# A change to a kernel

A Trainium2 kernel in raw Bass. Each change is traced through the code before it is run; then its result is given, and at the end why.

## The inputs

From the reference program:

~~~python
D_MODEL = 1024
BATCH = 1
SEQ = 512
DEPTH = 2
CHUNK = 64
N_A_LAYERS = DEPTH // 2
N_B_LAYERS = DEPTH - N_A_LAYERS
A_HEADS = 8
A_KEY_DIM = 128
A_VAL_DIM = D_MODEL // A_HEADS
A_FORGET_DIM = A_HEADS * A_KEY_DIM
A_IN_DIM = 2 * A_FORGET_DIM + 2 * D_MODEL
B_HEADS = 16
B_HEAD_DIM = D_MODEL // B_HEADS
B_DIM = B_HEADS * B_HEAD_DIM
B_PAST_CHUNKS = 8
B_BAND = (B_PAST_CHUNKS + 1) * CHUNK
REL_CLIP = 256
N_REL = REL_CLIP + CHUNK
FFN_DIM = -(-8 * D_MODEL // (3 * 256)) * 256
NORM_EPS = 1e-6
N_MOD = 6
MASK_VALUE = -1e30
MIN_FORGET = 1e-30
DEPTH_2 = 1
D_INNER = D_MODEL
M_WIDTH = D_INNER // 2
M_HEADS = 4
M_HEAD_DIM = M_WIDTH // M_HEADS
H_WIDTH = D_INNER - M_WIDTH
H_GROUPS = 8
HYENA_ORDER = 2
N_DIR = 2
CHUNK_2 = 128
FILTER_EMB = 33
FILTER_HIDDEN = 64
N_SIN = 3
DECAY_TARGET = 1e-2
FAST_DECAY_PCT = 0.3
SLOW_DECAY_PCT = 1.5
D_FF = 4 * D_MODEL
N_GATE = 2 * N_DIR * M_HEADS
EPS = 1e-6
OFF_MQ = 0
OFF_MK = OFF_MQ + M_WIDTH
OFF_HV = OFF_MK + M_WIDTH
def setup_inputs(seed=0):
    out = dict(first_inputs(seed))
    for name, value in second_inputs(seed + 1).items():
        if name != "x":
            out[name + "_2"] = value
    return out
def setup_inputs(seed=0):
    import zlib
    import numpy as np
    out = dict(_drawn_inputs(seed))
    spreads = {}
    factors = {'norm_mix': 6.774,
     'norm_ffn': 4.657,
     'a_out_norm': 7.838,
     'kv_norm': 8.0,
     'b_rel_bias': 2.927}
    for name, (base, spread) in spreads.items():
        noise = np.random.default_rng([zlib.crc32(name.encode()), seed]).standard_normal(out[name].shape)
        drawn = base * np.exp(spread * noise) if base else spread * noise
        out[name] = __import__('jax').numpy.asarray(drawn.astype(out[name].dtype))
    for name, factor in factors.items():
        out[name] = (out[name] * factor).astype(out[name].dtype)
    return out
~~~

## The kernel

This version passes the check below. Parts that the changes do not touch are left out, as marked.

~~~python
import itertools
import math
from contextlib import ExitStack
import concourse.bass as bass
from concourse import mybir
F32 = mybir.dt.float32
F32R = mybir.dt.float32r
I8 = mybir.dt.int8
ALU = mybir.AluOpType
ACT = mybir.ActivationFunctionType
AX = mybir.AxisListType
P = 128
SEQ = 512
D = 1024
KC = D // P
TB = SEQ // P
# ... lines 17 to 23 left out
M_HEADS = 4
HW = 512
D_FF = 4 * D
FH = 64
FE = 33
# ... lines 29 to 39 left out
VEC = {}
_at = 0
for _n, _w in VEC_ORDER:
    VEC[_n] = (_at, _at + _w)
    _at += _w
NVEC = _at
FFN_CH = FFN // P
MLP_CH = D_FF // P
FFN_G = FFN_CH // 2
MLP_G = MLP_CH // 2
M_DIRECT = 8
# ... lines 51 to 56 stand in the diff
    def w(label, n, mods=0):
        for i in range(n):
            s.append(("W", label, i))
            s.extend([("M",)] * mods)
# ... lines 61 to 69 stand in the diff
    left = [32]
    def ffn(layer):
# ... lines 72 to 103 left out
HEAD_START = [16, 35, 46, 58, 70, 90, 101, 114, 125]
def plan_heads():
    at = {}
    for h in range(A_HEADS):
        first, gap = HEAD_START[h], HEAD_START[h + 1] - HEAD_START[h]
# ... lines 109 to 135 left out
MOD_POINTS = [(M_DIRECT, 2), (M_POOLED, 5), (24, 6), (52, 13), (NM, NVMOD)]
# ... lines 137 to 143 left out
def plan_outputs():
    first, ready, frees, used = {}, [], [], {}
    places, before, last = [], [], {}
    count = {"act": 0, "dve": 0}
    events = [0]
    def out(label, n, who, share=1, slots=(), banks=None):
        first.setdefault(label, len(ready))
        for i in range(n):
            if i % share == 0:
                count[who] += 1
            frees.append((who, count[who]))
            places.append(banks[i % len(banks)] if banks else len(places) % 4)
            before.append(last.get(places[-1]))
            last[places[-1]] = len(places) - 1
            events[0] += 1
            ready.append(events[0])
            if slots and (i + 1) % (n // len(slots)) == 0:
                used[W_AT[slots[(i + 1) // (n // len(slots)) - 1]]] = events[0]
    def part(slot):
# ... lines 163 to 171 stand in the diff
    for label, i in A_SLOTS:
        if label == "p0":
# ... lines 174 to 216 left out
FIRST, READY, FREES, USED, PLACE, BEFORE = plan_outputs()
# ... lines 218 to 231 left out
NG = 4
MRING = 6
MLP_SUM = 5
FROM_NORM = {"mix0": 0, "ffn0": 8, "kv": 16, "mix1": 24, "ffn1": 32}
def build(nc, A, stop=None):
    hi_ring, raw_ring = 2, 3
    ctx = ExitStack()
    with ctx:
        def sb(name, shape, dt=F32):
            return ctx.enter_context(nc.sbuf_tensor(name, shape, dt))
        def sem(name):
            return ctx.enter_context(nc.semaphore(name))
# ... lines 244 to 249 left out
        g_hi = sb("g_hi", [P, NG, SEQ], F32R)
        g_lo = sb("g_lo", [P, NG, SEQ], F32R)
        H = sb("H", [P, KC, SEQ])
        vec = sb("vec", [P, NVEC])
# ... lines 254 to 267 left out
        scr = sb("scr", [P, 8, SEQ])
# ... lines 269 to 277 left out
        class Arena:
            def __init__(self, at=0):
                self.at = at
            def __call__(self, words):
                a = self.at
                self.at += words
                assert self.at <= pool_words, self.at
                return pool[:, a:a + words]
        def view(ap, *dims):
# ... lines 287 to 294 stand in the diff
        f_a = view(ar(4 * SEQ), 4, SEQ)
# ... lines 296 to 307 stand in the diff
        a_v = view(ar(TB * D), TB, D)
        a_y = view(ar(KC * SEQ), KC, SEQ)
        a_gate = view(ar(4 * SEQ), 4, SEQ)
        a_q = view(ar(2 * SEQ), 2, SEQ)
        a_k = view(ar(2 * SEQ), 2, SEQ)
# ... lines 313 to 317 left out
        ar = Arena()
# ... lines 319 to 321 left out
        ar = Arena()
# ... lines 323 to 333 left out
        ar = Arena()
# ... lines 335 to 357 left out
        ar = Arena(M_HEADS * SEQ)
# ... lines 359 to 365 left out
        spec_dram = nc.dram_tensor("spectra", (2, 2, TB, P, HW), F32).ap()
# ... lines 367 to 369 left out
        mod_sum, mod_col, acol_done = sem("mod_sum"), sem("mod_col"), sem("acol_done")
        product = sem("product")
        free = {"act": sem("out_free_act"), "dve": sem("out_free_dve")}
        gfree = {"act": sem("gram_free_act"), "dve": sem("gram_free_dve")}
        gram_ready = sem("gram_ready")
        vec_in, filt_in, x_in, mask_in, rel_in0, rel_in1, m_in = (
            sem(x) for x in ("vec_in", "filt_in", "x_in", "mask_in", "rel_in0", "rel_in1", "m_in"))
        rel_in = [rel_in0, rel_in1]
        rel_ready, mask_ready, taps_in = sem("rel_ready"), sem("mask_ready"), sem("taps_in")
        w4_in, row_done, row_out = sem("w4_in"), sem("row_done"), sem("row_out")
        const_ready = sem("const_ready")
        cact_ready, lb_d, lb_e, lb_ready = sem("cact_ready"), sem("lb_d"), sem("lb_e"), sem("lb_ready")
        h_upd, sq_done, sq_add = sem("h_upd"), sem("sq_done"), sem("sq_add")
        n_col, n_root, n_diag, n_bc = (sem(x) for x in ("n_col", "n_root", "n_diag", "n_bc"))
        u_t, u_h, u_l = sem("u_t"), sem("u_h"), sem("u_l")
# ... lines 385 to 392 stand in the diff
            sem(x) for x in ("at_s", "at_sc", "at_mx", "at_e", "at_p", "at_tr", "at_pt", "at_v"))
        cv_y, cv_q, tr_done, tr_ev = (sem(x) for x in ("cv_y", "cv_q", "tr_done", "tr_ev"))
        ml_sum = sem("ml_sum")
        mg_q, mg_e, mg_l, mg_rows, mg_tr, mg_cc, mg_em = (
            sem(x) for x in ("mg_q", "mg_e", "mg_l", "mg_rows", "mg_tr", "mg_cc", "mg_em"))
        ml_mb, ml_a, ml_w, ml_m, ml_s, ml_p, ml_num, ml_nev, ml_den, ml_rd, ml_bc, ml_h, ml_sq, ml_bf = (
            sem(x) for x in ("ml_mb", "ml_a", "ml_w", "ml_m", "ml_s", "ml_p", "ml_num", "ml_nev", "ml_den", "ml_rd",
                             "ml_bc", "ml_h", "ml_sq", "ml_bf"))
        ml_g = sem("ml_g")
        ml_col, ml_root, ml_diag, ml_nbc, ml_y = (sem(x) for x in ("ml_col", "ml_root", "ml_diag", "ml_nbc", "ml_y"))
        sp_in = [sem("sp_in0"), sem("sp_in1")]
        hy_y, hy_sq, hy_rs, hy_rt, hy_n, hy_tr, hy_yf = (
            sem(x) for x in ("hy_y", "hy_sq", "hy_rs", "hy_rt", "hy_n", "hy_tr", "hy_yf"))
        out_done = sem("out_done")
        p_col, p_mean, p_sq = (sem(x) for x in ("p_col", "p_mean", "p_sq"))
# ... lines 408 to 410 left out
        def vcol(name, i=0):
            return vec[:, VEC[name][0] + i:VEC[name][0] + i + 1]
# ... lines 413 to 418 left out
        def free_of(n):
            who, value = FREES[n]
            return free[who], value
# ... lines 422 to 431 left out
        def finished(name, c):
            first = {"ffn0": "wo0", "kv": f"fo0_{FFN_G - 1}", "ffn1": "wo1", "final": f"fo1_{FFN_G - 1}", "post2": "wo2",
# ... lines 434 to 445 left out
        def o_ready(pc):
            return (g_l, G_O + pc + 1) if pc < 4 else (u_l, U_O + pc - 3)
        def left_half(ap, m):
            return ap.rearrange("p (n two m) -> p n two m", two=2, m=m)[:, :, 0, :]
        def right_half(ap, m):
            return ap.rearrange("p (n two m) -> p n two m", two=2, m=m)[:, :, 1, :]
# ... lines 452 to 460 stand in the diff
                if s >= raw_ring:
                    kind, n = where[s - raw_ring]
                    if kind == "W":
                        sp.wait_ge(lo_done, n + 1)
                    elif n < M_ROWS:
                        sp.wait_ge(row_done, n + 1)
                    else:
                        sp.wait_ge(*summed(n))
                if item[0] == "W":
                    src = A["wts"][W_SOURCE[w]]
                    where.append(("W", w))
                    w += 1
                else:
                    src = A["wts"][M_SOURCE + m]
# ... lines 475 to 482 left out
        def _(pl):
            links = [0]
            def link(ins):
                ins.then_inc(plink, 1)
                links[0] += 1
                pl.wait_ge(plink, links[0])
            def sum_mods():
                pl.wait_ge(u_l, U_FFN0 + KC)
                for m in range(M_POOLED, NM):
                    s = M_STREAM[m]
                    src = raw[s % raw_ring]
# ... lines 494 to 497 left out
                    link(pl.tensor_tensor(src[:, 0:512], src[:, 0:512], src[:, 512:1024], ALU.add))
                    if m >= MRING:
                        pl.wait_ge(mod_sum, m - MRING + 1)
                    pl.tensor_tensor(macc[:, m % MRING, :], src[:, 0:256], src[:, 256:512], ALU.add).then_inc(m_pooled, 1)
            pl.memset(zcol[:, 0:1], 0.0).then_inc(const_ready, 1)
# ... lines 503 to 514 stand in the diff
            pl.wait_ge(u_l, U_MIX1 + KC)
            for h in range(B_HEADS):
                if h >= 4:
                    pl.wait_ge(at_sc, pair_event(h - 4, TB - 1) + 1)
                pl.dma_start(b_T[:, h % 4, :], A["rel"][h]).then_inc(rel_in[h % 2], 16)
# ... lines 520 to 524 left out
            pl.dma_start(m_tri, A["tri"]).then_inc(m_in, 16)
            pl.dma_start(m_sel[0:M_HEADS, :, :], A["sel"]).then_inc(m_in, 16)
# ... lines 527 to 567 left out
        def _(pe):
            events = [0]
            def three(out, lh, ll, rh, rl, start, stop):
                pe.matmul(out, lh, rh, start=start, stop=False, skip_group_check=True)
                pe.matmul(out, lh, rl, start=False, stop=False, skip_group_check=True)
                return pe.matmul(out, ll, rh, start=False, stop=stop, skip_group_check=True)
            def complete(mm, n=None, slot=None):
                mm.then_inc(product, 1)
                events[0] += 1
                assert n is None or READY[n] == events[0], (n, READY[n], events[0])
                assert slot is None or USED[slot] == events[0], (slot, USED[slot], events[0])
            def claim(n):
                if BEFORE[n] is not None:
                    pe.wait_ge(*free_of(BEFORE[n]))
                return bank[PLACE[n]]
# ... lines 583 to 599 left out
            def row_mod(m):
                s = M_STREAM[m]
                src = raw[s % raw_ring]
                pe.wait_ge(cact_ready, 1)
                pe.wait_ge(raw_in[s % raw_ring], 16 * (s // raw_ring + 1))
                for k in range(KC):
                    mm = pe.matmul(bank[6][0:1, 256 * m:256 * (m + 1)], cact[:, k:k + 1], src[:, k * 256:(k + 1) * 256],
                                   start=(m == 0 and k == 0), stop=(k == KC - 1), skip_group_check=True)
                mm.then_inc(row_done, 1)
# ... lines 609 to 617 left out
            def slot_std(label, i, first, count, nout=2, hook=None):
                w, hi, lo = weights(label, i)
                banks = [claim(first + j) for j in range(nout)]
# ... lines 621 to 631 left out
            def slot_tok(label, i, first, count, hook=None):
                w, hi, lo = weights(label, i)
# ... lines 634 to 648 left out
            def slot_four(label, i, first, hi_src, lo_src, ready, start=True, stop=True):
                w, hi, lo = weights(label, i)
# ... lines 651 to 664 left out
            def slot_out(label, g, first, gcount):
                w, hi, lo = weights(label, g)
# ... lines 667 to 675 left out
            def mlp_slot(g):
                w, hi, lo = weights("mi", g)
                banks = [claim(FIRST[f"mi{g}"] + j) for j in range(2)]
# ... lines 679 to 694 left out
            def norm(name):
                n = NORM[name]
                pe.wait_ge(sq_add, 8 * (MAIN[name] + 1))
                if n:
# ... lines 699 to 705 stand in the diff
                    n = 2 * i + x
# ... lines 707 to 755 stand in the diff
            for j in range(1, 5):
                sin_block(0, j, u_low, lambda k: (u_l, k + 1))
            mod_columns(2)
            mod_columns(3)
            cos_part(1, u_high, lambda k: (u_l, 4 + k + 1), W_AT[("spec", 0)])
# ... lines 761 to 857 left out
            def query_steps(i):
                w, hi, lo = weights("qq", i)
                banks = [claim(FIRST["qq"] + 2 * i + j) for j in range(2)]
# ... lines 861 to 869 left out
            def out_steps(i):
                w, hi, lo = weights("wo1", i)
                banks = [claim(FIRST["wo1"] + 2 * i + j) for j in range(2)]
# ... lines 873 to 965 left out
            for what in range(2):
                for d in range(2):
                    for j in range(TB):
                        c = (what * 8 + d * TB + j) * M_HEADS
                        rows = (gs if what == 0 else gt)[0:M_HEADS, d, j * P:(j + 1) * P]
# ... lines 971 to 973 left out
            def bound(h, d):
                b = 4 + 2 * h + d if h < 2 else 0
                pe.matmul(bank[b][:, :], m_sel[0:M_HEADS, h, :], gi[0:M_HEADS, d, :], start=True, stop=True).then_inc(ml_mb, 1)
# ... lines 977 to 992 left out
            def gate_steps():
                for h in range(M_HEADS):
                    w, hi, lo = weights("mo", h // 2)
# ... lines 996 to 1014 left out
                        fill(1)
# ... lines 1016 to 1030 stand in the diff
                        o = m_off[d][i]
                        mm = pe.matmul(bank[4 + d][:, a:z], m_v[:, i, h * P:(h + 1) * P], m_w[:, 2 * (h % 2) + d, o:o + z - a],
                                       start=(i == order[0]), stop=(i == order[-1]), skip_group_check=True)
                    mm.then_inc(ml_num, 1)
                if h + 2 < M_HEADS:
                    if h:
                        pe.wait_ge(ml_a, 2 * (h + 2))
# ... lines 1038 to 1042 left out
                else:
                    pe.wait_ge(ml_a, 4)
# ... lines 1045 to 1081 left out
            for o in (0, 1):
                for table, f in FORWARD:
                    if table == "a":
                        w, hi, lo = None, hi_c, lo_c
                    else:
                        w, hi, lo = weights("dft", 2 * o + 1)
# ... lines 1088 to 1097 left out
                first = FIRST[f"iy{o}"]
# ... lines 1099 to 1112 left out
                w, hi, lo = weights("dft", 2 * o + 2)
# ... lines 1114 to 1124 left out
            def out_slot(i):
                w, hi, lo = weights("wo2", i)
                banks = [claim(FIRST["wo2"] + 2 * i + j) for j in range(2)]
# ... lines 1128 to 1192 left out
        def _(act):
            fed = [0]
            def feed(upto):
                while fed[0] <= min(upto, NW - 1):
                    w = fed[0]
                    s = W_STREAM[w]
                    act.wait_ge(raw_in[s % raw_ring], 16 * (s // raw_ring + 1))
                    if PREV[w] is not None:
                        act.wait_ge(product, USED[PREV[w]])
                    act.activation(w_hi[RING[w]][:, :], raw[s % raw_ring][:, :], ACT.Copy).then_inc(hi_done, 1)
                    fed[0] += 1
            def ahead(label, i):
                feed(W_AT[(label, i)] + hi_ring - 1)
            def read(n):
                act.wait_ge(product, READY[n])
                return bank[PLACE[n]]
# ... lines 1209 to 1216 left out
            def root(n):
                act.wait_ge(n_col, n + 1)
                scale = 1.0 / P if 1 <= n <= A_HEADS else 1.0 / D
                act.activation(rt[:, 0:TB], bank[6][:, 0:TB], ACT.Sqrt, bias=zcol[:, 1:2], scale=scale).then_inc(n_root, 1)
            def upper_u(name, count, shift, reuse, between=None):
                fp = FROM_NORM[name]
                for c in range(KC):
                    act.wait_ge(u_t, fp + c + 1)
                    act.wait_ge(product, reuse(c))
                    act.activation(u_hi[:, c, :], tn[c % 4], ACT.Identity, bias=shift(c)).then_inc(u_h, 1)
                    if between and c % 2:
                        between(c // 2)
            def modulated(name, count, scale, shift, reuse, between=None):
                act.wait_ge(mod_col, shift + 1)
                upper_u(name, count, lambda c: mcol(shift, c), reuse, between)
            act.wait_ge(vec_in, 16)
            act.wait_ge(const_ready, 4)
# ... lines 1234 to 1246 stand in the diff
                dst = g_hi[:, t, :] if o == 0 else u_hi[:, 4 + t, :]
                act.activation(dst, tap_sum[t], ACT.Copy).then_inc(g_h if o == 0 else u_h, 1)
            def upper_dif(o, t):
                act.wait_ge(*free_of(FIRST[f"taps{o}"] + 2 * t + 1) if t else (tap_done, 2 * o + 2))
                dst = u_hi[:, t, :] if o == 0 else g_hi[:, t, :]
                act.activation(dst, tap_dif[t], ACT.Copy).then_inc(u_h if o == 0 else g_h, 1)
            half = 0
            def spectrum(o, f):
# ... lines 1255 to 1263 stand in the diff
                else:
                    act.activation(st, b[:, :], ACT.Copy, scale=2.0 / (2 * SEQ)).then_inc(spec_ev, 1)
                    half += 1
                    act.wait_ge(spec_ev, half)
# ... lines 1268 to 1306 stand in the diff
                        root(1 + h)
                    if kind == "out":
# ... lines 1309 to 1453 left out
            def middle_tap(n, c, count):
                act.wait_ge(*free_of(n))
                act.activation(cv[:, count % 2, :], cx[:, count % 2, :], ACT.Identity, bias=vcol("conv_b", c),
                               scale=vcol("conv_w", 20 + c)).then_inc(cv_y, 1)
# ... lines 1458 to 1460 left out
            for i in range(4):
                ahead("mqk", i)
                for c in (2 * i, 2 * i + 1):
                    if c >= 2:
                        act.wait_ge(cv_q, c - 1)
                    middle_tap(FIRST["mqk"] + c, c, c)
                for c in (2 * i, 2 * i + 1):
                    query_key(c)
                if i == 0:
# ... lines 1470 to 1475 stand in the diff
                    act.activation(gt[0:M_HEADS], gt[0:M_HEADS], ACT.Ln, bias=onec[0:M_HEADS, 0:1]).then_inc(mg_l, 1)
            def weights_of(h, d):
                act.wait_ge(ml_a, 2 * h + d + 1)
# ... lines 1479 to 1609 left out
        def _(dve):
            links = [0]
            def link(ins):
                ins.then_inc(vlink, 1)
                links[0] += 1
                dve.wait_ge(vlink, links[0])
            fed = [0]
            def take_mods(point):
                sums, vectors = MOD_POINTS[point]
                dve.wait_ge(mod_sum, sums)
                for e in range(MOD_POINTS[point - 1][1] if point else 0, vectors):
# ... lines 1621 to 1623 left out
                    if e in SCALES:
                        idx, gain = SCALES[e]
                        dve.wait_ge(mod_col, e + 1)
                        dve.scalar_tensor_tensor(acol[:, idx * KC:(idx + 1) * KC], modc[:, e * KC:(e + 1) * KC], 1.0, vcols(gain),
                                                 ALU.add, ALU.mult).then_inc(acol_done, 1)
                dve.wait_ge(mod_col, vectors)
            def feed(upto):
                while fed[0] <= min(upto, NW - 1):
                    w = fed[0]
                    dve.wait_ge(hi_done, w + 1)
                    dve.tensor_tensor(w_lo[RING[w]][:, :], raw[W_STREAM[w] % raw_ring][:, :], w_hi[RING[w]][:, :].bitcast(F32),
                                      ALU.subtract).then_inc(lo_done, 1)
                    fed[0] += 1
            def ahead(label, i):
                feed(W_AT[(label, i)] + hi_ring - 1)
            def read(n):
                dve.wait_ge(product, READY[n])
                return bank[PLACE[n]]
# ... lines 1642 to 1650 stand in the diff
                if c == 0:
                    if name == "mlp_pre2":
                        dve.wait_ge(n_col, NORM["post2"] + 1)
                    elif name == "mlp_post2":
                        dve.wait_ge(p_col, 1)
                    elif NORM[name]:
                        dve.wait_ge(n_col, NORM[name])
                    dve.tensor_copy(ssum, sq[0]).then_inc(sq_add, 1)
                else:
                    dve.wait_ge(sq_add, 8 * k + c)
                    dve.tensor_tensor(ssum, ssum, sq[c % 2], ALU.add).then_inc(sq_add, 1)
            def sums(name):
                for c in range(KC):
                    add_square(name, c)
# ... lines 1665 to 1673 left out
            def normalised(name, n, count, gain, shift=None):
# ... lines 1675 to 1677 left out
                def lower(c):
                    dve.wait_ge(u_h, count + c + 1)
                    hi = u_hi[:, c, :].bitcast(F32)
# ... lines 1681 to 1697 left out
            def residual(first, c, gate, before):
# ... lines 1699 to 1701 left out
                dve.scalar_tensor_tensor(H[:, c, :], b[:, :], mcol(gate, c), H[:, c, :], ALU.mult, ALU.add).then_inc(free["dve"], 1)
            def sum_mod(m, k):
                s = M_STREAM[m]
                src, acc = raw[s % raw_ring], macc[:, m % MRING, :]
                if k == 0:
# ... lines 1707 to 1710 left out
                    dve.tensor_scalar(acc, src[:, 0:256], cact[:, 0:1], None, ALU.mult).then_inc(m_step, 1)
                else:
                    dve.wait_ge(m_step, (KC - 1) * M_STEPPED.index(m) + k)
                    ins = dve.scalar_tensor_tensor(acc, src[:, k * 256:(k + 1) * 256], cact[:, k:k + 1], acc, ALU.mult, ALU.add)
                    ins.then_inc(m_hooked if k == KC - 1 else m_step, 1)
            dve.wait_ge(vec_in, 16)
            dve.wait_ge(const_ready, 4)
            dve.tensor_tensor(lbt[:, 0, :], vcols("a_lb"), vcols("a_lb"), ALU.subtract).then_inc(lb_d, 1)
            dve.wait_ge(lb_e, 1)
            link(dve.reciprocal(lbt[:, 2, :], lbt[:, 1, :]))
            link(dve.tensor_tensor(lbt[:, 3, :], lbt[:, 1, :], lbt[:, 2, :], ALU.mult))
            link(dve.tensor_tensor(lbt[:, 4, :], lbt[:, 3, :], lbt[:, 3, :], ALU.subtract))
            link(dve.tensor_scalar(lbt[:, 5, :], lbt[:, 4, :], -1.0, 1.0, ALU.mult, ALU.add))
            link(dve.tensor_scalar(lbt[:, 6, :], lbt[:, 5, :], -1.0, None, ALU.mult))
# ... lines 1725 to 1734 stand in the diff
                    link(dve.tensor_scalar(k, k, -ROUND, None, ALU.add))
# ... lines 1736 to 1788 stand in the diff
                    sum_mod(m, x)
            dve.wait_ge(mod_sum, M_ROWS)
            factors(0)
            for m in range(M_DIRECT - 2, M_DIRECT):
                for x in range(KC):
                    sum_mod(m, x)
# ... lines 1795 to 1802 stand in the diff
                lb, oml, noml = (lbt[:, x, h:h + 1] for x in (4, 5, 6))
                f, k = a_tot[:, h % 2, :], a_k[:, h % 2, :]
                dve.wait_ge(*free_of(FIRST[f"zf{h}"]))
                link(dve.tensor_scalar(f, zf, oml, lb, ALU.mult, ALU.add))
# ... lines 1807 to 1809 left out
                dve.tensor_scalar(k, zf, 1.0, noml, ALU.subtract, ALU.mult).then_inc(a_keys, 1)
# ... lines 1811 to 2027 left out
            rows = [x[0:M_HEADS] for x in (gi, gf, gt, gs)]
# ... lines 2029 to 2031 left out
            for i in range(4):
                ahead("mqk", i)
                if i:
                    for c in (2 * i, 2 * i + 1):
                        scaled_conv(FIRST["mqk"] + c, c)
                for c in (2 * i, 2 * i + 1):
                    outer_taps(FIRST["mqk"] + c, c, c)
# ... lines 2039 to 2044 stand in the diff
                        link(dve.tensor_copy(gf[0:M_HEADS, d, :], g_all[64 * d + 32:64 * d + 32 + M_HEADS, :]))
                    dve.scalar_tensor_tensor(r_t, r_f, -1.0, r_f, ALU.mult, ALU.max).then_inc(mg_q, 1)
                if i == 2:
                    dve.wait_ge(mg_l, 1)
                    link(dve.scalar_tensor_tensor(r_f, r_f, 0.0, r_t, ALU.min, ALU.subtract))
# ... lines 2050 to 2052 left out
                if i == 3:
# ... lines 2054 to 2057 left out
                    dve.tensor_tensor(r_t, r_t, r_i, ALU.add).then_inc(mg_rows, 1)
# ... lines 2059 to 2089 left out
            ahead("mo", 0)
            dve.wait_ge(mg_cc, 2)
            for h in range(M_HEADS):
# ... lines 2093 to 2098 stand in the diff
                link(dve.reciprocal(m_rd[:, 0:8], m_dd[:, 0:8]))
                for d in range(2):
# ... lines 2101 to 2105 left out
                dve.tensor_tensor(m_h[:, h, :], scr[:, 2, :], bank[6][:, :], ALU.mult)
                link(dve.tensor_tensor(scr[:, 3, :], scr[:, 3, :], bank[7][:, :], ALU.mult))
# ... lines 2108 to 2115 stand in the diff
            for h in range(M_HEADS):
                dve.wait_ge(og_done, h + 1)
                dve.tensor_tensor(m_h[:, h, :], m_h[:, h, :], m_og[:, h, :], ALU.mult).then_inc(ml_g, 1)
            for i in range(6):
# ... lines 2120 to 2137 left out
                if i == 3:
                    for k in range(4):
                        lower_g(G_Z[0] + k, h_tok[0][:, k, :])
            for o in (0, 1):
                def lower_product(f, o=o):
                    lower_u(U_Y[o] + 2 * f, f, h_t[:, 2 + 2 * (f % 2), :])
                    lower_u(U_Y[o] + 2 * f + 1, 4 + f, h_t[:, 3 + 2 * (f % 2), :])
# ... lines 2145 to 2150 stand in the diff
                    dve.wait_ge(sp_in[f % 2], 32 * (e // 2 + 1))
                    dve.wait_ge(*free_of(FIRST[f"fa{o}_{f}"]))
                    b = read(FIRST[f"fb{o}_{f}"])
# ... lines 2154 to 2160 left out
                    dve.wait_ge(*free_of(FIRST[f"fb{o}_{f}"]))
                    dve.tensor_tensor(yc, aa, bb, ALU.subtract)
                    ins = dve.tensor_tensor(ys, ab, ba, ALU.add)
                    if f == 0:
                        link(ins)
                        dve.tensor_copy(yc[0:1, :], aa[0:1, :])
# ... lines 2167 to 2173 stand in the diff
                    for h in range(M_HEADS):
                        lower_g(G_M + h, m_h[:, h, :])
                for j in range(TB):
                    x = h_tok[o + 1][:, j, :]
                    dve.tensor_tensor(x, read(FIRST[f"iy{o}"] + j)[:, :], x, ALU.mult).then_inc(free["dve"], 1)
# ... lines 2179 to 2270 left out
W_SOURCE, PACKED = [], []
# ... lines 2272 to 2276 left out
M_SOURCE = len(PACKED)
def pack(inputs):
# ... lines 2279 to 2327 left out
    def rows(w, g):
        return by_rows(w[256 * g:256 * (g + 1)], 2)
    def slot(label, i):
# ... lines 2331 to 2349 left out
        src = {"wo0": f["a_w_out"][0], "kk": kv[:, :D], "qq": f["b_w_q"][0], "wo1": f["b_w_o"][0], "mqk": w2, "mo": w2[:, 3072:],
# ... lines 2351 to 2387 left out
def kernel(**inputs):
# ... lines 2389 to 2392 left out
    arrays, A = {}, {}
    for name, a in pack(inputs).items():
        a = np.ascontiguousarray(a)
        arrays[f"in_{name}"] = a
        A[name] = nc.dram_tensor(f"in_{name}", a.shape, mybir.dt.from_np(a.dtype), kind="ExternalInput").ap()
    A["out"] = nc.dram_tensor("out", (D, SEQ), F32, kind="ExternalOutput").ap()
# ... lines 2399 to 2401 left out
~~~

## The check

Each version is built for the chip and then run in the instruction-level simulator with its race detector on. The run must end, and the outputs must be finite and agree with the reference within bounds. A version can fail by a data race, a semaphore race, a deadlock, NaN or inf, wrong values, a read of memory that it has not written, or a refusal by the build. The simulator fills memory that was never written with NaN and refuses most reads of bytes that still belong to an earlier tile. The race detector takes semaphore waits and drains, with what follows from them, as order. Queue order serves between TensorE's matmuls and transposes, except in the row-tile case below; on another engine it does not order a compute instruction's write after an earlier compute instruction's read, whatever the distance. It also counts as data races, when nothing orders them, two engines on one PSUM bank and 32-partition quadrant, reads included; two matmuls from different row tiles of one tiling mode into one bank and quadrant; and two Pool instructions in which different Q7 cores both read or both write the same 16 partitions, the cores being counted from each operand's start partition. A wait on an engine's compute instruction covers its earlier compute instructions. Most reads of SBUF or PSUM bytes last written under another tensor's name are refused, padding included.

## Change 1, to the kernel above

~~~diff
--- before.py
+++ after.py
@@ -51,6 +51,7 @@
 M_HOOKED = 12
 M_POOLED = M_DIRECT + M_HOOKED
 M_ROWS = 2
+TAP_ORDER = (1, 2, 3, 0)
 M_STEPPED = list(range(M_ROWS, M_POOLED))
 def plan_stream():
     s = []
@@ -61,9 +62,8 @@
     def one(label, i, mods=0):
         s.append(("W", label, i))
         s.extend([("M",)] * mods)
-    s.extend([("M",)] * M_ROWS)
-    one("spec", 0, 1)
-    one("spec", 1, M_DIRECT - M_ROWS - 1)
+    one("spec", 0, M_ROWS)
+    one("spec", 1, M_DIRECT - M_ROWS)
     for idx, (label, i) in enumerate(A_SLOTS):
         one(label, i, 1 if 1 <= idx <= M_HOOKED else 0)
     w("wo0", 4)
@@ -163,9 +163,9 @@
         events[0] += 1
         used[W_AT[slot]] = events[0]
     out("filt", 6, "dve")
-    out("taps0", 2 * TB, "dve", banks=(4, 5))
+    out("taps0", 2 * TB, "dve", banks=(0, 1, 2, 3))
+    out("taps1", 2 * TB, "dve", banks=(4, 5))
     out("cosp0", 4, "act", banks=(0, 1, 2, 3))
-    out("taps1", 2 * TB, "dve", banks=(4, 5))
     out("sinp0", 5, "act", banks=(0, 1, 2, 3))
     out("cosp1", 4, "act", slots=[("spec", 0)], banks=(0, 1, 2, 3))
     out("sinp1", 5, "act", slots=[("spec", 1)], banks=(0, 1, 2, 3))
@@ -287,8 +287,8 @@
             letters = "abcd"[:len(dims)]
             return ap.rearrange(f"p ({' '.join(letters)}) -> p {' '.join(letters)}", **dict(zip(letters, dims)))
         ar = Arena()
-        f_w1 = ar(FH)
-        f_w2 = view(ar(2 * FH), 2, FH)
+        f_w1 = view(ar(2 * FH), 2, FH)
+        f_w2 = view(ar(4 * FH), 2, 2, FH)
         f_w4 = ar(4 * HW)
         f_z = ar(SEQ)
         f_h = view(ar(3 * SEQ), 3, SEQ)
@@ -296,12 +296,11 @@
         f_bias = ar(2 * HW)
         win = view(ar(TB * HW), TB, HW)
         tap = view(ar(4 * HW), 4, HW)
-        spec_st = view(ar(2 * HW), 2, HW)
+        spec_st = view(ar(4 * HW), 4, HW)
         spec_ny = ar(HW)
-        f_wd = ar(2 * HW)
         tap_sum = [tap[:, t, :] for t in range(TB)]
         tap_dif = [scr[:, 2 + t, :] for t in range(TB)]
-        f_row = scr[0:1, 1, :]
+        f_row = f_z[0:1, :]
         m_row = scr[0:1, 7, :]
         masks = ar(NLEV * P)
         ar = Arena()
@@ -385,8 +384,9 @@
         g_h, g_l = sem("g_h"), sem("g_l")
         vlink, plink = sem("vlink"), sem("plink")
         f_red, f_sin, tap_done, f_ws = sem("f_red"), sem("f_sin"), sem("tap_done"), sem("f_ws")
+        f_dup = sem("f_dup")
         spec_ev = sem("spec_ev")
-        spec_out = [sem("spec_out0"), sem("spec_out1")]
+        spec_out = [sem(f"spec_out{x}") for x in range(4)]
         a_keys, a_qf, a_lvl, a_os, a_yd, a_gated = (sem(x) for x in ("a_keys", "a_qf", "a_lvl", "a_os", "a_yd", "a_gated"))
         sg_done = sem("sg_done")
         at_s, at_sc, at_mx, at_e, at_p, at_tr, at_pt, at_v = (
@@ -452,9 +452,11 @@
         @block.sync
         def _(sp):
             sp.dma_start(vec[:, :], A["vec"]).then_inc(vec_in, 16)
-            sp.dma_start(f_w1[0:FE, :], A["filt_w1"]).then_inc(filt_in, 16)
+            for x in range(2):
+                sp.dma_start(f_w1[0:FE, x, :], A["filt_w1"]).then_inc(filt_in, 16)
             sp.dma_start(f_z[0:FE, :], A["filt_z"]).then_inc(filt_in, 16)
-            sp.dma_start(f_w2[0:FH, :, :], A["filt_w23"]).then_inc(filt_in, 16)
+            for x in range(2):
+                sp.dma_start(f_w2[0:FH, :, x, :], A["filt_w23"]).then_inc(filt_in, 16)
             where = []
             w = m = 0
             for s, item in enumerate(STREAM):
@@ -503,12 +505,31 @@
             pl.memset(zcol[:, 1:2], EPS).then_inc(const_ready, 1)
             pl.memset(onec[:, :], 1.0).then_inc(const_ready, 1)
             pl.memset(ones[:, :], 1.0).then_inc(const_ready, 1)
-            pl.wait_ge(filt_in, 16 * 3)
-            pl.dma_start(f_w4[0:FH, :], A["filt_w4"]).then_inc(w4_in, 16)
+            pl.wait_ge(vec_in, 16)
+            for name in ("filt_b", "filt_fr"):
+                a, z = VEC[name]
+                pl.tensor_copy(vec[FH:2 * FH, a:z], vec[0:FH, a:z]).then_inc(f_dup, 1)
+            pl.wait_ge(filt_in, 16 * 5)
+            for x in range(2):
+                pl.dma_start(f_w4[x * FH:(x + 1) * FH, :], A["filt_w4"]).then_inc(w4_in, 16)
             pl.dma_start(win, A["window"]).then_inc(taps_in, 16)
             pl.dma_start(f_bias[0:1, :], A["filt_bias"]).then_inc(taps_in, 16)
             pl.dma_start(ident[:, :], A["ident"]).then_inc(taps_in, 16)
             pl.dma_start(masks, A["masks"]).then_inc(mask_in, 16)
+            pl.wait_ge(w4_in, 32)
+            for x, op in ((0, ALU.add), (1, ALU.subtract)):
+                rows = slice(x * FH, (x + 1) * FH)
+                pl.tensor_tensor(f_w4[rows, 0:2 * HW], f_w4[rows, 0:2 * HW], f_w4[rows, 2 * HW:4 * HW], op).then_inc(f_ws, 1)
+            pl.wait_ge(taps_in, 16 * 3)
+            for o in (0, 1):
+                first = FIRST[f"taps{o}"]
+                a, b = tap_sum[0][0:1, :], tap_dif[0][0:1, :]
+                bias = f_bias[0:1, o * HW:(o + 1) * HW]
+                pl.wait_ge(*free_of(first + 1))
+                link(pl.tensor_tensor(f_row, a, b, ALU.add))
+                link(pl.tensor_scalar(f_row, f_row, 0.5, None, ALU.mult))
+                pl.tensor_tensor(a, f_row, bias, ALU.add).then_inc(tap_done, 1)
+                pl.tensor_tensor(b, f_row, bias, ALU.add).then_inc(tap_done, 1)
             pl.wait_ge(mask_in, 16)
             pl.tensor_copy(a_mask, masks.rearrange("p (l t) -> p l t", l=NLEV)).then_inc(mask_ready, 1)
             sum_mods()
@@ -699,7 +720,7 @@
                     pe.wait_ge(*released(n - 1))
                 norm_cols(n, ssum)
                 norm_bc(n)
-            pe.wait_ge(filt_in, 16 * 3)
+            pe.wait_ge(filt_in, 16 * 5)
             pe.wait_ge(const_ready, 4)
             for i in range(3):
                 for x in range(2):
@@ -707,49 +728,53 @@
                     b = claim(n)
                     c = x * SEQ // 2
                     if i == 0:
-                        mm = pe.matmul(b[0:FH, 0:SEQ // 2], f_w1[0:FE, :], f_z[0:FE, c:c + SEQ // 2], start=True, stop=True)
+                        mm = pe.matmul(b[:, 0:SEQ // 2], f_w1[0:FE, :, :], f_z[0:FE, c:c + SEQ // 2], start=True, stop=True)
                     else:
                         pe.wait_ge(f_sin, n - 1)
-                        mm = pe.matmul(b[0:FH, 0:SEQ // 2], f_w2[0:FH, i - 1, :], f_h[0:FH, i - 1, c:c + SEQ // 2], start=True, stop=True)
+                        mm = pe.matmul(b[:, 0:SEQ // 2], f_w2[0:FH, i - 1, :, :], f_h[0:FH, i - 1, c:c + SEQ // 2], start=True, stop=True)
                     complete(mm, n)
-                if i:
-                    row_mod(i - 1)
-            def taps(o):
-                for t in range(TB):
-                    for x, w4 in ((0, f_w4), (1, f_wd)):
-                        n = FIRST[f"taps{o}"] + 2 * t + x
-                        b = claim(n)
-                        complete(pe.matmul(b[:, :], f_h[0:FH, 2, t * P:(t + 1) * P], w4[0:FH, o * HW:(o + 1) * HW],
-                                           start=True, stop=True), n)
-            def cos_part(o, src, ready, slot=None):
+            def taps(o, t):
+                n = FIRST[f"taps{o}"] + 2 * t
+                banks = [claim(n), claim(n + 1)]
+                for x in range(2):
+                    rows = slice(x * FH, (x + 1) * FH)
+                    complete(pe.matmul(banks[x][:, :], f_h[rows, 2, t * P:(t + 1) * P], f_w4[rows, o * HW:(o + 1) * HW],
+                                       start=True, stop=True), n + x)
+            def cos_part(o, src, ready, slot=None, between=None):
                 _, hi, lo = weights("spec", 0)
                 first = FIRST[f"cosp{o}"]
                 banks = [claim(first + j) for j in range(4)]
                 sh, sl = src
-                for k in range(4):
-                    pe.wait_ge(*ready(k))
+                for x, k in enumerate(TAP_ORDER):
+                    pe.wait_ge(*ready(x))
                     for j in range(4):
                         c = k * 512 + j * P
-                        mm = three(banks[j][:, :], hi[:, c:c + P], lo[:, c:c + P], sh[:, k, :], sl[:, k, :], k == 0, k == 3)
-                        if k == 3:
+                        mm = three(banks[j][:, :], hi[:, c:c + P], lo[:, c:c + P], sh[:, k, :], sl[:, k, :], x == 0, x == 3)
+                        if x == 3:
                             complete(mm, first + j, slot if j == 3 else None)
+                    if between:
+                        between(x)
             def sin_block(o, j, src, ready, slot=None):
                 _, hi, lo = weights("spec", 1)
                 n = FIRST[f"sinp{o}"] + j
                 b = claim(n)
                 sh, sl = src
-                for k in range(4):
-                    pe.wait_ge(*ready(k))
+                for x, k in enumerate(TAP_ORDER):
+                    pe.wait_ge(*ready(x))
                     c = k * 512 + max(j - 1, 0) * P
-                    mm = three(b[:, :], hi[:, c:c + P], lo[:, c:c + P], sh[:, k, :], sl[:, k, :], k == 0, k == 3)
+                    mm = three(b[:, :], hi[:, c:c + P], lo[:, c:c + P], sh[:, k, :], sl[:, k, :], x == 0, x == 3)
                 complete(mm, n, slot)
             g_all4, u_low, u_high = (g_hi, g_lo), (u_hi[:, 0:4, :], u_lo[:, 0:4, :]), (u_hi[:, 4:8, :], u_lo[:, 4:8, :])
             pe.wait_ge(f_sin, 6)
             pe.wait_ge(f_ws, 2)
-            taps(0)
+            pe.wait_ge(taps_in, 16 * 3)
+            for t in range(TB):
+                taps(0, t)
+            row_mod(0)
+            taps(1, 0)
+            row_mod(1)
+            cos_part(0, g_all4, lambda k: (g_l, k + 1), between=lambda x: x < TB - 1 and taps(1, x + 1))
             row_columns()
-            cos_part(0, g_all4, lambda k: (g_l, k + 1))
-            taps(1)
             sin_block(0, 0, g_all4, lambda k: (g_l, k + 1))
             pe.wait_ge(sq_add, 8)
             norm_cols(0, ssum)
@@ -1016,15 +1041,15 @@
             head_scores(0)
             fill(2)
             for h in range(M_HEADS):
+                if 2 <= h + 1 < M_HEADS:
+                    pe.wait_ge(ml_a, 2 * (h + 1) + 1)
+                    bound(h + 1, 1)
                 pe.wait_ge(ml_p, 8 * (h + 1))
                 if h:
                     pe.wait_ge(ml_nev, 2 * h)
                 else:
                     pe.wait_ge(ml_a, 2)
                 for d in range(2):
-                    if d and 2 <= h + 1 < M_HEADS:
-                        pe.wait_ge(ml_a, 2 * (h + 1) + 1)
-                        bound(h + 1, 1)
                     order = range(TB) if d == 0 else range(TB - 1, -1, -1)
                     for i in order:
                         a, z = (i * P, SEQ) if d == 0 else (0, (i + 1) * P)
@@ -1234,13 +1259,13 @@
             act.activation(cact[:, :], vcols("c"), ACT.Silu).then_inc(cact_ready, 1)
             act.wait_ge(lb_d, 1)
             act.activation(lbt[:, 1, :], lbt[:, 0, :], ACT.Exp).then_inc(lb_e, 1)
-            act.wait_ge(filt_in, 16 * 3)
+            act.wait_ge(filt_in, 16 * 5)
             act.dma_start(H[:, :, :], A["x"].rearrange("(c p) t -> p c t", p=P)).then_inc(x_in, 16)
             for i in range(3):
                 for x in range(2):
                     c = x * SEQ // 2
                     act.wait_ge(f_red, 2 * i + x + 1)
-                    act.activation(f_h[0:FH, i, c:c + SEQ // 2], f_a[0:FH, 3, c:c + SEQ // 2], ACT.Sin).then_inc(f_sin, 1)
+                    act.activation(f_h[:, i, c:c + SEQ // 2], f_a[:, 3, c:c + SEQ // 2], ACT.Sin).then_inc(f_sin, 1)
             feed(0)
             def upper_sum(o, t):
                 act.wait_ge(*free_of(FIRST[f"taps{o}"] + 2 * t) if t else (tap_done, 2 * o + 1))
@@ -1255,9 +1280,9 @@
                 nonlocal half
                 n = FIRST[f"cosp{o}"] + f if f < TB else FIRST[f"sinp{o}"] + 1 + f - TB
                 e = 8 * o + f
-                if e >= 2:
-                    act.wait_ge(spec_out[e % 2], 16 * (e // 2))
-                st = spec_st[:, e % 2, :]
+                if e >= 4:
+                    act.wait_ge(spec_out[e % 4], 16 * (e // 4))
+                st = spec_st[:, e % 4, :]
                 b = read(n)
                 if f % TB:
                     act.activation(st, b[:, :], ACT.Copy, scale=2.0 / (2 * SEQ)).then_inc(free["act"], 1)
@@ -1268,39 +1293,39 @@
                     src, scale = (b[0:1, :], 1.0 / (2 * SEQ)) if f == 0 else (spec_ny[0:1, :], 1.0)
                     act.activation(st[0:1, :], src, ACT.Copy, scale=scale).then_inc(free["act"], 1)
                 act.wait_ge(free["act"], FREES[n][1])
-                act.dma_start(spec_dram[o, f // TB, f % TB], st).then_inc(spec_out[e % 2], 16)
+                act.dma_start(spec_dram[o, f // TB, f % TB], st).then_inc(spec_out[e % 4], 16)
             def nyquist(o):
                 n = FIRST[f"sinp{o}"]
                 act.activation(spec_ny[0:1, :], read(n)[0:1, :], ACT.Copy, scale=1.0 / (2 * SEQ)).then_inc(free["act"], 1)
                 act.wait_ge(free["act"], FREES[n][1])
-            for t in range(TB):
+            for t in TAP_ORDER:
                 upper_sum(0, t)
-                if t:
-                    upper_dif(0, t - 1)
-            upper_dif(0, TB - 1)
+            for t in TAP_ORDER:
+                upper_dif(0, t)
+            feed(1)
             act.wait_ge(row_done, M_ROWS)
             act.activation(m_row, bank[6][0:1, :], ACT.Copy).then_inc(row_out, 1)
-            feed(1)
             squares("mix0", H)
+            for t in TAP_ORDER:
+                upper_sum(1, t)
             for f in range(TB):
                 spectrum(0, f)
-            for t in range(TB):
-                upper_sum(1, t)
             nyquist(0)
             act.wait_ge(product, READY[FIRST["sinp0"]])
-            for t in range(TB):
+            for t in TAP_ORDER:
                 upper_dif(1, t)
             root(0)
             for f in range(TB, 2 * TB):
                 spectrum(0, f)
             for f in range(TB):
                 spectrum(1, f)
-            feed(2)
+                if f == 1:
+                    feed(2)
             nyquist(1)
             modulated("mix0", U_MIX0, SC1_0, SH1_0, lambda c: READY[FIRST["sinp0"] + 4] if c < 4 else READY[FIRST["sinp1"]],
                       lambda x: spectrum(1, TB + x))
-            act.wait_ge(spec_out[0], 16 * 8)
-            act.wait_ge(spec_out[1], 16 * 8)
+            for x in range(4):
+                act.wait_ge(spec_out[x], 16 * 4)
             def do(events):
                 for kind, h, step in events:
                     if kind == "columns":
@@ -1470,6 +1495,7 @@
                     act.wait_ge(*free_of(FIRST["mgate"]))
                     act.activation(g_all, g_all, ACT.Identity, bias=vcol("b_gates")).then_inc(mg_b, 1)
                 if i == 1:
+                    ahead("mqk", 2)
                     act.wait_ge(mg_q, 1)
                     act.activation(gt[0:M_HEADS], gt[0:M_HEADS], ACT.Exp, scale=-1.0).then_inc(mg_e, 1)
                     act.wait_ge(mg_e, 1)
@@ -1642,9 +1668,10 @@
             def lower_u(n, k, src):
                 dve.wait_ge(u_h, n + 1)
                 dve.tensor_tensor(u_lo[:, k, :], src, u_hi[:, k, :].bitcast(F32), ALU.subtract).then_inc(u_l, 1)
-            def lower_g(n, src):
+            def lower_g(n, src, at=None):
+                at = n % NG if at is None else at
                 dve.wait_ge(g_h, n + 1)
-                dve.tensor_tensor(g_lo[:, n % NG, :], src, g_hi[:, n % NG, :].bitcast(F32), ALU.subtract).then_inc(g_l, 1)
+                dve.tensor_tensor(g_lo[:, at, :], src, g_hi[:, at, :].bitcast(F32), ALU.subtract).then_inc(g_l, 1)
             def add_square(name, c):
                 k = MAIN[name]
                 dve.wait_ge(sq_done, 8 * k + c + 1)
@@ -1725,10 +1752,11 @@
             for i in range(3):
                 for x in range(2):
                     n, c = 2 * i + x, x * SEQ // 2
-                    a, k, r, s = (f_a[0:FH, y, c:c + SEQ // 2] for y in (1, 2, 0, 3))
+                    dve.wait_ge(f_dup, 2)
+                    a, k, r, s = (f_a[:, y, c:c + SEQ // 2] for y in (1, 2, 0, 3))
                     if i:
                         dve.wait_ge(f_sin, n - 1)
-                    dve.tensor_scalar(a, read(n)[0:FH, 0:SEQ // 2], vcol("filt_b", i)[0:FH], vcol("filt_fr", i)[0:FH],
+                    dve.tensor_scalar(a, read(n)[:, 0:SEQ // 2], vcol("filt_b", i), vcol("filt_fr", i),
                                       ALU.add, ALU.mult).then_inc(free["dve"], 1)
                     dve.wait_ge(*free_of(n))
                     link(dve.tensor_scalar(k, a, 1.0 / TWO_PI, ROUND, ALU.mult, ALU.add))
@@ -1736,53 +1764,42 @@
                     link(dve.scalar_tensor_tensor(r, k, -TWO_PI_HI, a, ALU.mult, ALU.add))
                     link(dve.scalar_tensor_tensor(r, k, -(TWO_PI - TWO_PI_HI), r, ALU.mult, ALU.add))
                     dve.tensor_scalar(s, r, 3.1415925, -3.1415925, ALU.min, ALU.max).then_inc(f_red, 1)
-            dve.wait_ge(w4_in, 16)
-            front, rear = f_w4[0:FH, 0:2 * HW], f_w4[0:FH, 2 * HW:4 * HW]
-            dve.tensor_tensor(f_wd[0:FH, :], front, rear, ALU.subtract).then_inc(f_ws, 1)
-            dve.wait_ge(f_ws, 1)
-            dve.tensor_tensor(front, front, rear, ALU.add).then_inc(f_ws, 1)
+            feed(0)
             dve.wait_ge(taps_in, 16 * 3)
             def window(o, t):
                 first = FIRST[f"taps{o}"] + 2 * t
                 if o:
-                    dve.wait_ge(g_l, t + 1)
-                    dve.wait_ge(u_l, t + 1)
+                    dve.wait_ge(g_l, TB)
+                    dve.wait_ge(u_l, TB)
                 for x, dst in ((0, tap_sum[t]), (1, tap_dif[t])):
                     dve.tensor_tensor(dst, read(first + x)[:, :], win[:, t, :], ALU.mult).then_inc(free["dve"], 1)
-                if t:
-                    return
-                dve.wait_ge(*free_of(first + 1))
-                if o:
-                    dve.wait_ge(sq_add, 8)
-                a, b = tap_sum[0][0:1, :], tap_dif[0][0:1, :]
-                link(dve.tensor_tensor(f_row, a, b, ALU.add))
-                bias = f_bias[0:1, o * HW:(o + 1) * HW]
-                dve.scalar_tensor_tensor(a, f_row, 0.5, bias, ALU.mult, ALU.add).then_inc(tap_done, 1)
-                dve.scalar_tensor_tensor(b, f_row, 0.5, bias, ALU.mult, ALU.add).then_inc(tap_done, 1)
             def lower_sum(o, t):
-                (lower_g(t, tap_sum[t]) if o == 0 else lower_u(4 + t, 4 + t, tap_sum[t]))
+                x = TAP_ORDER.index(t) if o == 0 else TB + TAP_ORDER.index(t)
+                (lower_g(x, tap_sum[t], t) if o == 0 else lower_u(x, 4 + t, tap_sum[t]))
             def lower_dif(o, t):
-                (lower_u(t, t, tap_dif[t]) if o == 0 else lower_g(4 + t, tap_dif[t]))
+                x = TAP_ORDER.index(t)
+                (lower_u(x, t, tap_dif[t]) if o == 0 else lower_g(TB + x, tap_dif[t], t))
             for t in range(TB):
                 window(0, t)
-                if t == 1:
-                    feed(0)
-                if t:
-                    lower_sum(0, t - 1)
-            lower_sum(0, TB - 1)
-            for t in range(TB):
+            for t in TAP_ORDER:
+                lower_sum(0, t)
+            for t in TAP_ORDER:
                 lower_dif(0, t)
+            window(1, 0)
             feed(1)
+            window(1, 1)
             dve.wait_ge(x_in, 16)
-            sums("mix0")
+            for c in range(4):
+                add_square("mix0", c)
+            window(1, 2)
+            for c in range(4, KC):
+                add_square("mix0", c)
+            window(1, 3)
+            for t in TAP_ORDER:
+                lower_sum(1, t)
             for x in range(KC):
                 sum_mod(2, x)
-            for t in range(TB):
-                window(1, t)
-                if t:
-                    lower_sum(1, t - 1)
-            lower_sum(1, TB - 1)
-            for t in range(TB):
+            for t in TAP_ORDER:
                 lower_dif(1, t)
             for m in range(3, M_DIRECT - 2):
                 for x in range(KC):
@@ -1795,8 +1812,8 @@
             feed(2)
             take_mods(MODS_MIX0)
             modulated("mix0", 0, U_MIX0, SC1_0, SH1_0)
-            dve.wait_ge(spec_out[0], 16 * 8)
-            dve.wait_ge(spec_out[1], 16 * 8)
+            for x in range(4):
+                dve.wait_ge(spec_out[x], 16 * 4)
             dve.wait_ge(mask_ready, 1)
             link(dve.memset(a_p, 0.0))
             def head_keys(h):
@@ -2039,6 +2056,7 @@
                 for c in (2 * i, 2 * i + 1):
                     update_H(c)
                 if i == 1:
+                    ahead("mqk", 2)
                     dve.wait_ge(mg_b, 1)
                     for d in range(2):
                         dve.tensor_copy(gi[0:M_HEADS, d, :], g_all[64 * d:64 * d + M_HEADS, :])
@@ -2093,6 +2111,8 @@
                 if h + 1 < M_HEADS:
                     masked(h + 1)
                     scaled_out(FIRST["mo"] + h, m_og[:, h, :])
+                if h == 2:
+                    ahead("mo", 1)
                 dve.wait_ge(ml_den, h + 1)
                 link(dve.tensor_tensor(m_dd[:, 0:8], bank[6][:, 0:8], em[:, :, h], ALU.max))
                 link(dve.scalar_tensor_tensor(m_dd[:, 0:8], bank[6][:, 0:8], -1.0, m_dd[:, 0:8], ALU.mult, ALU.max))
@@ -2108,8 +2128,6 @@
                 dve.tensor_tensor(m_h[:, h, :], m_h[:, h, :], scr[:, 3, :], ALU.add).then_inc(ml_h, 1)
                 if h + 2 < M_HEADS:
                     exponents(h + 2, 1)
-                if h == 1:
-                    ahead("mo", 1)
             scaled_out(FIRST["mo"] + M_HEADS - 1, m_og[:, M_HEADS - 1, :])
             ahead("h2", 0)
             dve.wait_ge(ml_h, M_HEADS)
@@ -2145,6 +2163,7 @@
                 for f in range(4):
                     e = 4 * o + f
                     if f == 3:
+                        lower_product(2)
                         ahead("dft", 2 * o + 1)
                     if f >= 2:
                         dve.wait_ge(u_l, U_Y[o] + 2 * (f - 1))
@@ -2167,7 +2186,7 @@
                         ins = dve.tensor_copy(ys[0:1, :], bb[0:1, :])
                     ins.then_inc(hy_y, 1)
                     dve.wait_ge(hy_y, e + 1)
-                    if f:
+                    if f in (1, 2):
                         lower_product(f - 1)
                 lower_product(3)
                 if o:
~~~

### Trace

1. The hunks, in order.
- `TAP_ORDER = (1, 2, 3, 0)`; the stream starts with spec 0, then two M rows, then spec 1.
- `plan_outputs`: taps0 on banks 0-3, taps1 (banks 4, 5) moved before cosp0.
- Arena: `f_w1`, `f_w2`, `spec_st` doubled, `f_wd` removed; `f_row` moves to `f_z[0:1, :]`.
- New `f_dup`; `spec_out` becomes four semaphores.
- SP: five filter DMAs on `filt_in`.
- Pool: copies `vec` rows 0:64 to 64:128; two `f_w4` DMAs; in-place add/subtract; the row-0 tap fix.
- PE: 128-column filter matmuls; `taps(o, t)` on two row halves; new order; `bound(h + 1, 1)` moved earlier.
- ACT: 128-partition Sin, four spectrum slots, new order, extra `ahead("mqk", 2)`.
- DVE: `lower_g(at)`, `f_dup` wait, new order, moved `ahead` calls and `lower_product(2)`.

2. Filter loads. Five DMAs give `filt_in` = 80, and PE, ACT and Pool all wait `16 * 5`. `f_w2[0:FH, i - 1, :, :]` is 2 × 64 contiguous columns, so the output has 128 partitions, matching `b[:, 0:256]`. Both halves carry the same weights, and `f_h` rows 64:128 duplicate rows 0:64.

3. Pool copies. For `filt_b` and `filt_fr`, `tensor_copy(vec[FH:2 * FH, a:z], vec[0:FH, a:z])` follows `pl.wait_ge(vec_in, 16)`. With cores counted from each operand's start, the first copy reads 0:64 with cores 0-3 and writes 64:128 with cores 0-3. The second copy has the same mapping, so no partition group is read, or written, by different cores. DVE reads these columns after `dve.wait_ge(f_dup, 2)`.

4. Pool add and subtract. After `pl.wait_ge(w4_in, 32)` come two instructions: x=0 on rows 0:64, x=1 on rows 64:128. Partitions are disjoint, and both inputs of each start on one partition. Is x=1 unordered against the second `vec` copy, which wrote partitions 64:128? Both use cores 0-3 for those partitions, so the mapping agrees. The `const_ready` memsets wrote 128 partitions from 0, so partitions 64-79 were written by core 4 there and by core 0 in the copy. The question is whether the memsets are ordered before the copy. Pool waits only on `vec_in`, an SP DMA; the memsets increment `const_ready`, and Pool never waits on it in the printed lines.

5. That suspicion followed. `pl.memset(ones[:, :], 1.0)` writes partitions 0:128, cores 0-7 in natural order. The next Pool engine instruction is `tensor_copy(vec[64:128, a:z], ...)`, whose output starts at 64: core 0 for 64-79, core 1 for 80-95. The memset used cores 4 and 5 there. The check names "two Pool instructions in which different Q7 cores both read or both write the same 16 partitions". `zcol`, `onec` and `ones` have their shapes in lines left out, but `zcol[:, 1:2]` is the bias of an activation on `rt[:, 0:TB]` from `bank[6][:, 0:TB]`, so it spans 128 partitions. The only wait between them is `pl.wait_ge(vec_in, 16)`, and SP issues that DMA first, with no wait before it. The Trainium skill's GPSIMD Engine Reference states that consecutive Pool instructions are no barrier between cores. The two instructions touch different tensors, though; read literally the rule counts partitions, read narrowly it needs common bytes. This is a possible race, not a certain one.

6. PE row tiles. `taps(0, t)` issues rows 0:64 into bank 0 (t=0), and rows 64:128 into bank 1; t=1 uses 2, 3; t=2 uses 0, 1 again after `claim`. Even banks always get row tile 0, odd banks row tile 64, and `claim` waits on the DVE read, which followed `product`. taps1 uses 4 and 5 the same way. `claim(n + 1)` before the first matmul waits only on earlier outputs. Among the `taps` matmuls no two row tiles meet in a bank.

7. Event order. PE completes taps0 (8 events), taps1 t=0, then t=1..3 through `between` at x=0,1,2, then cosp0 at x=3. This equals the plan order, so the `READY` asserts hold. DVE frees in order window(0, 0..3), window(1, 0..3), matching `FREES`.

8. Deadlock test. `taps(1, 1)` claims bank 4, freed by `window(1, 0)`, which waits `g_l` ≥ 4 and `u_l` ≥ 4, both earlier on DVE. They need ACT's `upper_sum(0, ·)` and `upper_dif(0, ·)`, with t=0 needing `tap_done` 1 and 2 from Pool, which needs only taps0. DVE `feed(1)` needs ACT `feed(1)`, which needs stream item 3 in raw slot 0; SP waits `lo_done` ≥ 1, given by DVE `feed(0)`. `row_mod` reads items 1 and 2, loaded without waits. `window(1, 2)` follows `add_square` 0-3, which need ACT's `squares`, after `row_done` = 2; PE raises that before `cos_part`. The chain is free of cycles as far as printed; `squares` is left out.

9. Write after read on taps. `window(1, t)` overwrites `tap_sum[t]`, `tap_dif[t]` after `g_l` ≥ 4 and `u_l` ≥ 4, which follow ACT's reads through `g_h`, `u_h`. Pool's o=0 writes to row 0 precede them by `tap_done`.

10. `f_row` in `f_z`. PE's last read of `f_z` is outputs 0-1; Pool waits `free_of(first + 1)`, a later DVE count downstream of `product`. For o=1, `f_row` is rewritten after the o=0 reads; `free_of(taps1 + 1)` follows `u_l` ≥ 4, hence `tap_done` ≥ 2, which closes it. Inside o=0, `a` is written after `link`ed reads. ACT's read of `tap_dif[0]` waits `tap_done` 2o+2.

11. Counts. `g_h`: four sums (o=0) then four difs (o=1), index x matches `TAP_ORDER`. `u_h`: 1-4 dif0, 5-8 sum1. `upper_sum(1, t)` now precedes the spectra and writes `u_hi[:, 4 + t]`, not yet read. `upper_dif(1, t)` writes `g_hi` after `READY[FIRST["sinp0"]]`; `g_lo` follows through `g_h`.

12. Spectrum slots. e=4 waits `spec_out[0]` ≥ 16, e=15 waits `spec_out[3]` ≥ 48; each ends at 64 = `16 * 4`. One DMA per semaphore is in flight. Arena growth is 64 + 128 + 1024 − 1024 = 192 words.

13. `bound(h + 1, 1)` for h+1 = 2, 3 writes bank 0 after `ml_a` ≥ 5, 7, the same wait as before, now ahead of `ml_p`. The body of ACT's `weights_of` and DVE's `exponents`, which reads bank 0 here, are left out. The moved `ahead` calls and `lower_product(2)` keep the `u_l` order 0, 1, 2, 3; their partners, ACT's `ahead("mqk", 2)` apart, are left out.

14. Weighing. The counts, banks and waits close on printed lines. The one open point is step 5: Pool writes to partitions 64:128 from a start of 64, with no wait after the full-width memsets. The check's wording names partitions and core counting from the operand's start, which is exactly this shape, and it arises at the very start on every schedule. If it applies, the run is forecast to stop there with a data race.

Verdict before the run: it fails with a data race (chance of passing: 47 in 100).

### Result

The version failed with a data race.

~~~text
RaceCondition: Serialization hazard (Pool instruction with Q7 core 4 writing SBUF partitions 64-79 then Pool instruction with Q7 core 0 writing SBUF partitions 64-79): the earlier instruction is Pool instruction #8 and engine Pool is only synchronized with Pool instructions through #4 when the current instruction issues; two Q7 cores both reading, or both writing, the same 16 SBUF partitions at the same time can corrupt data and hang the Pool engine (seen on trn2 hardware). Make the Pool engine wait for the earlier instruction's completion before it issues the current one.
Earlier instruction:
I-509 :  PL Memset out=[dt.float32@ones_set:[[128, 128], [1, 128]]] mode=Const constant=1065353216  update:S[const_ready]++1
Current instruction:
I-511 :  PL TensorCopy wait:S[vec_in]>=16 out=[dt.float32@vec_set+19753:[[304, 64], [1, 3]]] in=[dt.float32@vec_set+297:[[304, 64], [1, 3]]]  update:S[f_dup]++1
~~~

## Trying a fix

Step 5 found this fault. The message's earlier instruction #8 is `ones` by core 4, the later one the `filt_b` copy by core 0, both writing partitions 64-79. The repair here is a Pool wait for all four `const_ready` increments before the first copy.

~~~diff
--- before.py
+++ after.py
@@ -506,4 +506,5 @@
             pl.memset(onec[:, :], 1.0).then_inc(const_ready, 1)
             pl.memset(ones[:, :], 1.0).then_inc(const_ready, 1)
+            pl.wait_ge(const_ready, 4)
             pl.wait_ge(vec_in, 16)
             for name in ("filt_b", "filt_fr"):
~~~

The fourth increment comes from the `ones` memset itself, so the copies start after all memsets, with no new cycle. The two copies and the `f_w4` row halves agree on cores 0-3. The full-width mask copy comes after `plink` waits, which cover the half-row instructions. No count or space changes. The main risk is a second fault behind this early stop, in the reordered ACT and DVE work or at `bound(h + 1, 1)`, whose partners are left out. Chance of passing: 80 in 100.

The patched version passed the check.

The run confirms that `pl.wait_ge(const_ready, 4)` ends the reported race and that no second fault was behind it; the patched version was not run on a chip. The patch cures the fault: the wait also orders the memsets before the `f_w4` subtract, which starts at partition 64. It gives up only the overlap of the memsets with the copies and with the Pool DMA issues that follow. The wait could equally stand after `pl.wait_ge(vec_in, 16)`.

## Why change 1 failed

The check's rule decides: two Pool instructions in which different Q7 cores write the same 16 partitions need an order, each core being counted from its operand's start, and different tensors do not exempt them. Before the change, DMA issues followed the memsets, and the next printed Pool compute instruction was the full-width mask copy. The message reports corruption and hangs on trn2 hardware.

The trace in hindsight. Step 5 decided it. The message settles its doubt between the literal and the narrow reading: common partitions suffice, common bytes are not needed. Step 4 raised the memset order for the copy but did not pair the memsets with the `f_w4` subtract, which also starts at partition 64. In the patched version the one wait before the copies precedes both. Step 5 inferred the width of `zcol` from its use; steps 8 and 13 rested in part on left-out lines.

To carry over. When a change adds a Pool instruction whose operand starts at a partition other than 0, count its cores from that start and compare them with the earlier and the later Pool instructions that read, or write, the same 16 partitions, whatever the tensor. Where the cores differ, look between the two for a drain or a Pool wait that the earlier one's completion must precede, directly or through other engines; a wait on an unrelated DMA does not order them.
